# A change to a kernel

A Trainium2 kernel in Tile. Each change is traced through the code before it is run; then its result is given, and at the end why.

## The reference

~~~python
import math
import jax, jax.numpy as jnp
from jax import lax
import numpy as np
D_MODEL = 1024
BATCH = 1
SEQ = 512
DEPTH = 1
CHUNK = 64
Q_BLOCK = 128
N_MEM = 256
MIX_WIDTH = D_MODEL
FOX_WIDTH = MIX_WIDTH // 2
HGRN_WIDTH = MIX_WIDTH - FOX_WIDTH
FOX_HEAD_DIM = 64
FOX_HEADS = FOX_WIDTH // FOX_HEAD_DIM
HGRN_KEY_DIM = 128
HGRN_HEADS = HGRN_WIDTH // HGRN_KEY_DIM
HGRN_VAL_DIM = HGRN_WIDTH // HGRN_HEADS
X_HEADS = 4
X_HEAD_DIM = D_MODEL // X_HEADS
D_FF = 4 * D_MODEL
EPS = 1e-6
SPLITS = (FOX_WIDTH, FOX_WIDTH, FOX_WIDTH, FOX_HEADS, HGRN_WIDTH, HGRN_WIDTH, HGRN_WIDTH, HGRN_WIDTH)
IN_COLS = sum(SPLITS)
kernel_name = "hymba_fox_hgrn2_memory_block"
def rmsnorm(x, g):
    xf = x.astype(jnp.float32)
    y = xf * lax.rsqrt(jnp.mean(xf * xf, axis=-1, keepdims=True) + EPS)
    return (y * g.astype(jnp.float32)).astype(x.dtype)
def fox_attention(q, k, v, log_f):
    b_, h_, s_, d_ = q.shape
    nb = s_ // Q_BLOCK
    scale = 1.0 / math.sqrt(d_)
    F = jnp.cumsum(log_f, axis=-1)
    qb = q.reshape(b_, h_, nb, Q_BLOCK, d_).transpose(2, 0, 1, 3, 4)
    Fb = F.reshape(b_, h_, nb, Q_BLOCK).transpose(2, 0, 1, 3)
    pos = jnp.arange(s_, dtype=jnp.int32).reshape(nb, Q_BLOCK)
    key_pos = jnp.arange(s_, dtype=jnp.int32)
    def block(args):
        qi, Fi, pi = args
        s = jnp.einsum('bhqd,bhkd->bhqk', qi, k).astype(jnp.float32) * scale
        s = s + Fi[..., None] - F[:, :, None, :]
        mask = pi[:, None] >= key_pos[None, :]
        s = jnp.where(mask, s, -jnp.inf)
        p = jax.nn.softmax(s, axis=-1)
        return jnp.einsum('bhqk,bhkd->bhqd', p.astype(v.dtype), v)
    out = lax.map(block, (qb, Fb, pos))
    return out.transpose(1, 2, 0, 3, 4).reshape(b_, h_, s_, d_)
def hgrn2_chunkwise(q, f_logit, i, lb):
    b_, s_, _ = q.shape
    n_c = s_ // CHUNK
    def heads(t, d):
        return t.astype(jnp.float32).reshape(b_, n_c, CHUNK, HGRN_HEADS, d).transpose(1, 0, 3, 2, 4)
    lbh = lb.astype(jnp.float32).reshape(HGRN_HEADS, 1, HGRN_KEY_DIM)
    f = lbh + (1.0 - lbh) * jax.nn.sigmoid(heads(f_logit, HGRN_KEY_DIM))
    kk = 1.0 - f
    g = jnp.log(f)
    qq = jax.nn.silu(heads(q, HGRN_KEY_DIM))
    ii = heads(i, HGRN_VAL_DIM)
    causal = jnp.tril(jnp.ones((CHUNK, CHUNK), dtype=bool))
    def step(state, inp):
        qc, kc, ic, gc = inp
        bcum = jnp.cumsum(gc, axis=2)
        diff = bcum[:, :, :, None, :] - bcum[:, :, None, :, :]
        decay = jnp.exp(jnp.where(causal[:, :, None], diff, -jnp.inf))
        attn = jnp.einsum('bhtd,bhsd,bhtsd->bhts', qc, kc, decay)
        intra = jnp.einsum('bhts,bhsv->bhtv', attn, ic)
        inter = jnp.einsum('bhtd,bhdv->bhtv', qc * jnp.exp(bcum), state)
        b_last = bcum[:, :, -1]
        k_dec = kc * jnp.exp(b_last[:, :, None, :] - bcum)
        new_state = jnp.exp(b_last)[..., None] * state + jnp.einsum('bhsd,bhsv->bhdv', k_dec, ic)
        return new_state, intra + inter
    s0 = jnp.zeros((b_, HGRN_HEADS, HGRN_KEY_DIM, HGRN_VAL_DIM), jnp.float32)
    _, outs = lax.scan(step, s0, (qq, kk, ii, g))
    return outs.transpose(1, 0, 3, 2, 4).reshape(b_, s_, HGRN_HEADS, HGRN_VAL_DIM)
def memory_cross_attention(h, mem_n, w_q, w_kv, w_o):
    b_, s_, _ = h.shape
    m_ = mem_n.shape[1]
    q = (h @ w_q).reshape(b_, s_, X_HEADS, X_HEAD_DIM)
    kv = mem_n @ w_kv
    k, v = jnp.split(kv, 2, axis=-1)
    k = k.reshape(b_, m_, X_HEADS, X_HEAD_DIM)
    v = v.reshape(b_, m_, X_HEADS, X_HEAD_DIM)
    s = jnp.einsum('bshd,bmhd->bhsm', q, k).astype(jnp.float32) / math.sqrt(X_HEAD_DIM)
    p = jax.nn.softmax(s, axis=-1)
    o = jnp.einsum('bhsm,bmhd->bshd', p.astype(v.dtype), v).reshape(b_, s_, D_MODEL)
    return o @ w_o
def setup_inputs(seed: int = 0) -> dict:
    key = jax.random.key(seed)
    ks = jax.random.split(key, 20)
    nrm = lambda k, shape, s: jax.random.normal(k, shape, jnp.float32) * s
    gain = lambda k, shape: 1.0 + 0.02 * jax.random.normal(k, shape, jnp.float32)
    return {
        "x": nrm(ks[0], (BATCH, SEQ, D_MODEL), 1.0),
        "mem": nrm(ks[1], (BATCH, N_MEM, D_MODEL), 1.0),
        "norm_mix_g": gain(ks[2], (DEPTH, D_MODEL)),
        "w_in": nrm(ks[3], (DEPTH, D_MODEL, IN_COLS), D_MODEL ** -0.5),
        "fox_f_bias": 1.0 + 0.1 * jax.random.normal(ks[4], (DEPTH, FOX_HEADS), jnp.float32),
        "hgrn_lb_logits": nrm(ks[5], (DEPTH + 1, HGRN_WIDTH), 0.1),
        "hgrn_norm_g": gain(ks[6], (DEPTH, HGRN_VAL_DIM)),
        "w_out": nrm(ks[7], (DEPTH, MIX_WIDTH, D_MODEL), MIX_WIDTH ** -0.5),
        "norm_x_g": gain(ks[8], (DEPTH, D_MODEL)),
        "norm_mem_g": gain(ks[9], (DEPTH, D_MODEL)),
        "w_xq": nrm(ks[10], (DEPTH, D_MODEL, D_MODEL), D_MODEL ** -0.5),
        "w_xkv": nrm(ks[11], (DEPTH, D_MODEL, 2 * D_MODEL), D_MODEL ** -0.5),
        "w_xo": nrm(ks[12], (DEPTH, D_MODEL, D_MODEL), D_MODEL ** -0.5),
        "norm_ff_g": gain(ks[13], (DEPTH, D_MODEL)),
        "w1": nrm(ks[14], (DEPTH, D_MODEL, D_FF), D_MODEL ** -0.5),
        "w2": nrm(ks[15], (DEPTH, D_FF, D_MODEL), D_FF ** -0.5),
        "final_norm_g": gain(ks[16], (D_MODEL,)),
    }
def reference(x, mem, norm_mix_g, w_in, fox_f_bias, hgrn_lb_logits, hgrn_norm_g, w_out,
              norm_x_g, norm_mem_g, w_xq, w_xkv, w_xo, norm_ff_g, w1, w2, final_norm_g):
    b_, s_, _ = x.shape
    lbs = jnp.cumsum(jax.nn.softmax(hgrn_lb_logits.astype(jnp.float32), axis=0), axis=0)
    split_idx = list(np.cumsum(SPLITS)[:-1])
    h = x
    for l in range(DEPTH):
        hn = rmsnorm(h, norm_mix_g[l])
        proj = hn @ w_in[l]
        fq, fk, fv, ff, gq, gf, gi, gg = jnp.split(proj, split_idx, axis=-1)
        to_heads = lambda t: t.reshape(b_, s_, FOX_HEADS, FOX_HEAD_DIM).transpose(0, 2, 1, 3)
        log_f = jax.nn.log_sigmoid((ff + fox_f_bias[l]).astype(jnp.float32)).transpose(0, 2, 1)
        fox_out = fox_attention(to_heads(fq), to_heads(fk), to_heads(fv), log_f)
        fox_out = fox_out.transpose(0, 2, 1, 3).reshape(b_, s_, FOX_WIDTH)
        rec = hgrn2_chunkwise(gq, gf, gi, lbs[l])
        rec = rmsnorm(rec, hgrn_norm_g[l]) * jax.nn.silu(
            gg.astype(jnp.float32).reshape(b_, s_, HGRN_HEADS, HGRN_VAL_DIM))
        rec = rec.reshape(b_, s_, HGRN_WIDTH).astype(h.dtype)
        h = h + jnp.concatenate([fox_out, rec], axis=-1) @ w_out[l]
        mem_n = rmsnorm(mem, norm_mem_g[l])
        h = h + memory_cross_attention(rmsnorm(h, norm_x_g[l]), mem_n, w_xq[l], w_xkv[l], w_xo[l])
        u = rmsnorm(h, norm_ff_g[l]) @ w1[l]
        h = h + jnp.square(jax.nn.relu(u)) @ w2[l]
    return rmsnorm(h, final_norm_g)
_drawn_inputs = setup_inputs
def setup_inputs(seed=0):
    import zlib
    import numpy as np
    out = dict(_drawn_inputs(seed))
    spreads = {}
    factors = {'norm_mix_g': 3.644,
     'fox_f_bias': 2.781,
     'hgrn_lb_logits': 8.0,
     'hgrn_norm_g': 6.769,
     'norm_x_g': 8.0,
     'norm_mem_g': 8.0,
     'norm_ff_g': 11.574,
     'final_norm_g': 8.212}
    for name, (base, spread) in spreads.items():
        noise = np.random.default_rng([zlib.crc32(name.encode()), seed]).standard_normal(out[name].shape)
        drawn = base * np.exp(spread * noise) if base else spread * noise
        out[name] = __import__('jax').numpy.asarray(drawn.astype(out[name].dtype))
    for name, factor in factors.items():
        out[name] = (out[name] * factor).astype(out[name].dtype)
    return out
~~~

## The kernel

This version passes the check below. Parts that the changes do not touch are left out, as marked.

~~~python
from collections import deque
from contextlib import ExitStack, nullcontext
import concourse.bass as bass
import concourse.tile as tile
from concourse import mybir
from concourse._compat import with_exitstack
from concourse.masks import make_identity
F32 = mybir.dt.float32
R = mybir.dt.float32r
U8 = mybir.dt.uint8
AF = mybir.ActivationFunctionType
ALU = mybir.AluOpType
AX = mybir.AxisListType
P = 128
S = 512
NT = S // P
D = 1024
KC = D // P
M = 256
WT = 256
# ... lines 21 to 23 left out
HG = 512
EPS = 1e-6
H1, H2, B0 = 1.0, 1.6, 3.0
GF = 5
WARM, WARM2 = 7, 4
P1, P2, P3, P4, PW = 20, 20, 20, 10, -20
MT, NF = 3, 2
F1, F2, F3, F4, B1 = 1.6, 2.7, 1.5, 1.0, 2.0
FX = (4.4, 4.4, 5.4, 5.4), (3.3, 3.9, 4.5, 5.1)
X1, X2, X3, X4 = 1.5, 2.0, 1.5, 2.0
# ... lines 34 to 41 stand in the diff
    tc: tile.TileContext,
    x: bass.AP,
    mem: bass.AP,
    norm_mix_g: bass.AP,
    w_in: bass.AP,
    fox_f_bias: bass.AP,
    hgrn_lb_logits: bass.AP,
    hgrn_norm_g: bass.AP,
# ... lines 50 to 60 left out
):
    nc = tc.nc
    te, ve, ac, gp = nc.tensor, nc.vector, nc.scalar, nc.gpsimd
    x, mem, w_in, w_out = x[0], mem[0], w_in[0], w_out[0]
    w_xq, w_xkv, w_xo, w1, w2 = w_xq[0], w_xkv[0], w_xo[0], w1[0], w2[0]
    out = out[0]
    cp = ctx.enter_context(tc.tile_pool(name="cp", bufs=1))
    wrp = ctx.enter_context(tc.tile_pool(name="wrp", bufs=2))
    whp = ctx.enter_context(tc.tile_pool(name="whp", bufs=4))
    wlp = ctx.enter_context(tc.tile_pool(name="wlp", bufs=4))
    ap_ = ctx.enter_context(tc.tile_pool(name="ap", bufs=4))
# ... lines 72 to 78 left out
    drp = ctx.enter_context(tc.tile_pool(name="drp", bufs=1, space=bass.MemoryType.DRAM))
# ... lines 80 to 83 left out
    def act_tile(name):
        return ap_.tile([P, KC, S], R, tag="act", name=name)
    def s4(shape, name, dt=F32):
        return s4p.tile([P] + shape, dt, tag="s4", name=name)
    def k4(shape, name, dt=F32):
        return k4p.tile([P] + shape, dt, tag="k4", name=name)
# ... lines 90 to 95 left out
    def sm(n, name):
        if n > 8:
            return s3p.tile([P, n], F32, tag="s3", name=name, padded_shape=[P, 32])
        return smp.tile([P, n], F32, tag="sm", name=name, padded_shape=[P, 8])
    def mm(name, shape=(S,)):
        return mmp.tile([P] + list(shape), F32, tag="mm", name=name)
    def pvt(name):
        return pvp.tile([P, S], F32, tag="pv", name=name)
# ... lines 104 to 107 left out
    def f(a):
        return a.bitcast(F32)
    def panel(w, n0):
        return [(slice(0, WT), w[:, n0 : n0 + WT].rearrange("(k p) n -> p k n", p=P))]
    def wide(w, *n0s):
        n = S // len(n0s)
        return [
            [(slice(i * n, (i + 1) * n), w[k0 * P : (k0 + 4) * P, n0 : n0 + n].rearrange("(k p) n -> p k n", p=P)) for i, n0 in enumerate(n0s)]
# ... lines 116 to 125 stand in the diff
            (slice(0, P), w_in[:, p * P : (p + 1) * P].rearrange("(k p) n -> p k n", p=P)),
            (slice(P, 2 * P), w_in[:, 512 + p * P : 512 + (p + 1) * P].rearrange("(k p) n -> p k n", p=P)),
        ]
    specs += [pair(0), pair(1), panel(w_in, 1024 + WT), pair(2), *wide(w_xkv, D), pair(3), *wide(w_xkv, D + S)]
    LATE = len(specs)
    for j in range(4):
        specs.append(panel(w_xkv, j * WT))
    for w in (w_out, w_xq, w_xo):
        for j in range(4):
            specs.append(panel(w, j * WT))
    NG = DFF // HG
    stream = []
    state = {"used": 0, "halves": 0}
    copies, copied = deque(), set()
    UW, UK = WT + FH, KC // 2
    def new_parts(shape, name):
        pad = [P, UK * (UW + FH)]
        hi = whp.tile([P, shape[0] * shape[1]], R, tag="wh", name=f"wh{name}", padded_shape=pad)
        lo = wlp.tile([P, shape[0] * shape[1]], R, tag="wl", name=f"wl{name}", padded_shape=pad)
        return [t.rearrange("p (k n) -> p k n", k=shape[0]) for t in (hi, lo)]
    def split_of(hi, lo, raw):
        def split(what="hl"):
            at = None
            if "h" in what:
                at = ac.activation(hi, raw, AF.Copy)
            if "v" in what:
                ve.tensor_copy(hi, raw)
            if "l" in what:
                at_lo = ve.tensor_tensor(lo, raw, f(hi), ALU.subtract)
                return at or at_lo
            return at
        return split
    def load_unit(name, spec, ks, parts=1, between=None):
        nw = max(sl.stop for sl, _ in spec)
        uk = ks.stop - ks.start
        hi, lo = new_parts([uk, nw], name)
        state["halves"] += 1
        if len(stream) >= LATE and state["halves"] % 3 == 0:
# ... lines 164 to 169 left out
        for q in range(parts):
            qs, src_ks = slice(q * nk, (q + 1) * nk), slice(ks.start + q * nk, ks.start + (q + 1) * nk)
            for sl, src in spec:
                nc.sync.dma_start(raw_[:, qs, sl], src[:, src_ks, :])
            if between is not None:
                between(q)
            for _ in range(next((n for at, n in reversed(COPIES.items()) if len(stream) >= at), 0)):
                if copies:
                    tc.keep_in_program_order(copies.popleft()())
            splits.append(split_of(hi[:, qs, :], lo[:, qs, :], raw_[:, qs, :]))
        return (hi, lo), splits
    def load_next(parts=2, between=None):
        i = len(stream)
        if i >= len(specs):
# ... lines 184 to 191 left out
        stream.append(tuple([u[x] for u in units] for x in range(2)))
        return splits
    def next_panel():
        while len(stream) < min(state["used"] + 2, len(specs)):
            for split in load_next():
                with ahead(PW):
                    split()
        r = stream[state["used"]]
        state["used"] += 1
        return r
# ... lines 202 to 206 left out
    def gemm_fm(ps, wt, col, ahi, alo, n=S, order=range(KC), begun=False):
        whi, wlo = wt
        sl = slice(col, col + P)
        for n_, k in enumerate(order):
            hi, lo = chunk(ahi, k, slice(0, n)), chunk(alo, k, slice(0, n))
# ... lines 212 to 214 left out
            at = te.matmul(ps, wl, hi, start=False, stop=k == order[-1])
            yield presum.tick(3 * n / 2400, at)
    def gemm_tm(ps, wt, ahi, alo, tb, nk=KC):
        whi, wlo = wt
        sl = slice(tb * P, (tb + 1) * P)
        for k in range(nk):
            hi, lo = chunk(ahi, k, sl), chunk(alo, k, sl)
# ... lines 222 to 225 left out
            at = te.matmul(ps, lo, wh, start=False, stop=k == nk - 1)
            yield presum.tick(3 * n / 2400, at)
    def gemm_wide(pss, ahi, alo, done):
        for half in range(2):
            whi, wlo = next_panel()
            for u in range(2):
                for tb, ps in enumerate(pss):
                    sl = slice(tb * P, (tb + 1) * P)
                    for kk in range(2):
                        k = 4 * half + 2 * u + kk
                        hi, lo = chunk(ahi, k, sl), chunk(alo, k, sl)
                        te.matmul(ps, hi, whi[u][:, kk, :], start=k == 0, stop=False)
                        te.matmul(ps, hi, wlo[u][:, kk, :], start=False, stop=False)
                        at = te.matmul(ps, lo, whi[u][:, kk, :], start=False, stop=k == KC - 1)
# ... lines 240 to 244 left out
    class Fill:
# ... lines 246 to 248 left out
        def add(self, gen, name=None):
            self.q.append((gen, name))
        def step(self):
            gen, _ = self.q[0]
# ... lines 253 to 270 left out
    fill = Fill()
    def run_now(gen):
        for _ in gen:
# ... lines 274 to 280 left out
    def load_x(g, n=WT):
        gs = slice(g, g + n)
        nc.sync.dma_start(xt[:, :, gs], x[:, gs].rearrange("(t p) n -> p t n", p=P))
    def more_x(q):
        if q == 0:
            load_x(P, P)
        if q < 3:
            load_x((q + 1) * WT)
# ... lines 289 to 291 left out
    act0 = sm(1, "act0")
    ac.activation(act0, zero[:, 0:1], AF.Identity)
    first = load_next(4, more_x)
    rows = t2("rows", F32, (P,))[0:33, :]
    for r, src in ((0, norm_x_g), (8, norm_mem_g), (16, norm_ff_g)):
        nc.sync.dma_start(rows[r : r + 8, :], src[0].rearrange("(k p) -> k p", p=P))
    nc.sync.dma_start(rows[24:25, :], hgrn_norm_g)
    nc.sync.dma_start(rows[25:33, :], hgrn_lb_logits.rearrange("r (k p) -> (r k) p", p=P))
    warm = pvt("warm")
    for _ in range(WARM):
# ... lines 302 to 306 left out
    def rstd_of(ms, n, name, r=None):
        e = sm(n, name + "e")
        gp.tensor_scalar(e, ms, 1.0, EPS, op0=ALU.mult, op1=ALU.add)
        if r is None:
            r = sm(n, name)
        gp.tensor_tensor(r, e, mhalf[:, 0:n], op=ALU.pow)
        return r
    def norm_rows(t, name):
        ms = sm(2, name + "m")
        for i in range(2):
            junk = t2(f"{name}j{i}")
            ac.activation(junk, t[:, i * S : (i + 1) * S], AF.Square, scale=1.0 / 32.0, accum_out=ms[:, i : i + 1])
        ve.tensor_tensor(ms[:, 0:1], ms[:, 0:1], ms[:, 1:2], ALU.add)
        r = rstd_of(ms[:, 0:1], 1, name + "r")
        ve.tensor_scalar(t, t, r, None, op0=ALU.mult)
    mlev = (1, 2, 4, 8, 16, 32, 64)
    mku = cp.tile([P, 2, 6, 32], U8, name="mku")
    for half in range(2):
        mkf = t2(f"mkf{half}", F32, (6, 64))
        gp.memset(mkf, 1.0)
        for li, m in enumerate(mlev[:-1]):
            v = mkf[:, li, :].rearrange("p (b m) -> p b m", m=m)
            nb = 64 // m
            o = half * m
            gp.affine_select(out=v, in_=v, compare_op=ALU.is_ge, fill=0.0, base=-o, pattern=[[-2 * m, nb], [0, m]], channel_multiplier=1)
            gp.affine_select(out=v, in_=v, compare_op=ALU.is_ge, fill=0.0, base=o + m - 1, pattern=[[2 * m, nb], [0, m]], channel_multiplier=-1)
        gp.tensor_tensor(mkf[:, :, 0:32], mkf[:, :, 0:32], mkf[:, :, 32:64], op=ALU.add)
        gp.tensor_copy(mku[:, half], mkf[:, :, 0:32])
    id64 = cp.tile([P, 64], F32, name="id64")
    gp.tensor_tensor(id64, ident[:, 0:64], ident[:, 64:128], op=ALU.add)
# ... lines 337 to 342 stand in the diff
    def block1(g, rc):
        r, c = int(rc[0]), int(rc[1])
        n0 = g * HG + c * WT
        return w1[r * S : (r + 1) * S, n0 : n0 + WT].rearrange("(k p) n -> p k n", p=P)
    def block2(g, rc):
        r, c = int(rc[0]), int(rc[1])
        k0 = g * HG + r * 2 * P
        return w2[k0 : k0 + 2 * P, c * S : (c + 1) * S].rearrange("(k p) n -> p k n", p=P)
    wsum = {}
    def sum_jobs(kind, g):
        block, shape = (block1, [P, UK, WT]) if kind == "u" else (block2, [P, 2, S])
        for name in SUMS:
            wsum[kind, g, name] = drp.tile(shape, F32, name=f"ws{kind}{g}{name}")
        def first(name):
            dma = nc.sync.dma_start(wsum[kind, g, name], block(g, SUMS[name][0]))
            copied.add((kind, g, name))
            return dma
        def sums():
            for name, (_, b) in SUMS.items():
                while (kind, g, name) not in copied:
                    copies.popleft()()
                src = wsum[kind, g, b] if b in SUMS else block(g, b)
                more = {"max_dma_last_dim": 2048} if b in SUMS else {}
                yield gp.dma_start(wsum[kind, g, name], src, accum_op=ALU.add, **more)
        return [lambda name=name: first(name) for name in SUMS], sums()
    class Presum:
        def __init__(self):
            self.jobs, self.spent, self.next, self.at = deque(), 0.0, PACE[0][0], None
        def emit(self):
            while self.jobs:
# ... lines 373 to 377 left out
                tc.add_manual_dep(dma.ins, self.at.ins.name, sync, reason="presum")
                if self.spent >= PACE[-1][0]:
                    tc.keep_in_program_order(dma)
# ... lines 381 to 383 left out
        def tick(self, us, at):
            self.spent, self.at = self.spent + us, at
            while self.jobs and self.spent >= self.next:
                gap = next(gap for begin, gap in reversed(PACE) if self.next >= begin)
                if gap is None:
                    self.next = min(begin for begin, _ in PACE if begin > self.next)
                    continue
                self.emit()
                self.next += gap
# ... lines 393 to 398 stand in the diff
        sets.append(sum_jobs("d", g))
    for i in range(0, len(sets), 2):
# ... lines 401 to 407 stand in the diff
    le = cp.tile([P, 2, 4], F32, name="le")
    lb, oml = cp.tile([P, 4], F32, name="lb"), cp.tile([P, 4], F32, name="oml")
    xps = {}
    def x_T(c):
        xps[c] = (tr, sc, pvt)[(0, 0, 1, 1, 2, 0, 0, 1)[c]](f"xn{c}")
        for tb in range(NT):
            te.transpose(xps[c][:, tb * P : (tb + 1) * P], xt[:, tb, c * P : (c + 1) * P], ident)
    def x_hi(c):
        ac.activation(hn_hi[:, c, :], xps[c], AF.Identity, scale=g_mix[:, c : c + 1])
# ... lines 417 to 432 stand in the diff
            ac.activation(junk, xt[:, tb, :], AF.Square, scale=1.0 / 32.0, accum_out=ms0[:, tb : tb + 1])
        else:
            ve.tensor_tensor_reduce(out=junk, in0=xt[:, tb, :], in1=xt[:, tb, :], scale=1.0 / D, scalar=0.0, op0=ALU.mult, op1=ALU.add, accum_out=ms0[:, tb : tb + 1])
    gmp = pvt("gmp")[:, 0:KC]
    te.transpose(gmp, gmr, ident[0:KC, 0:KC])
    g_mix = cp.tile([P, KC], F32, name="g_mix")
    with tc.manual_schedule(engines={mybir.EngineType.Activation, mybir.EngineType.DVE}):
        ve.tensor_copy(g_mix, gmp)
        x_T(0)
        warm = mm("warm2")
        for _ in range(WARM2):
# ... lines 444 to 448 left out
        wt0 = stream[0]
        state["used"] = 1
        gfps = [mm(f"gf{i}") for i in range(2)]
# ... lines 452 to 454 left out
        first_rows(wt0[0], hn_hi, True)
# ... lines 456 to 458 left out
        first_rows(wt0[0], hn_lo, False)
        first_rows(wt0[1], hn_hi, False)
        gfg = [gemm_fm(gfps[i], wt0, i * P, hn_hi, hn_lo, order=range(1, KC), begun=True) for i in range(2)]
        second = []
        def l_soft():
# ... lines 464 to 467 left out
            ve.tensor_tensor(le, gv[:, 25:33].rearrange("p (r k) -> p r k", r=2), lmx.unsqueeze(1).to_broadcast([P, 2, 4]), ALU.subtract)
# ... lines 469 to 473 left out
        jobs = (
            (first[1],),
            (lambda: x_park(0), lambda: x_park(1), first[2]),
            (first[3], lambda: second.extend(load_next())),
# ... lines 478 to 483 left out
        for c in range(KC):
            for g in gfg if c else ():
                next(g)
            if c + 2 < KC:
# ... lines 488 to 492 left out
        for g in gfg:
            assert next(g, None) is None
        x_park(7)
        wt1 = stream[1]
        state["used"] = 2
        third = load_next()
        gfps.append(mm("gf2"))
        gf2 = gemm_fm(gfps[2], wt1, 0, hn_hi, hn_lo)
        for _ in range(GF):
            next(gf2)
        r0t = cp.tile([P, 2, NT], F32, name="r0")
        r0, r16 = r0t[:, 0, :], r0t[:, 1, :]
        rstd_of(ms0, NT, "r0", r0)
        fb = cp.tile([P, FH], F32, name="fb")
        gp.tensor_copy(fb[:, 0:NT], r0)
        gp.dma_start(fb, fox_f_bias[0].partition_broadcast(P))
        pb = sc("rbc")
        for tb in range(NT):
            te.matmul(pb[:, tb * P : (tb + 1) * P], r0[:, tb : tb + 1].to_broadcast([P, P]), ident, start=True, stop=True)
# ... lines 512 to 514 left out
        gfps.append(mm("gf3"))
        gf3 = gemm_fm(gfps[3], wt1, P, hn_hi, hn_lo)
        Fg, Mv, Sa, Ag = [], [], [], []
        for hp in range(2):
            Fg.append(s4([2, S], f"F{hp}"))
            Mv.append(s4([2, S], f"mov{hp}"))
            Sa.append(s4([2, S], f"sta{hp}"))
# ... lines 522 to 529 left out
        def forget(h):
            F_ = Fg[h // 2][:, h % 2, :]
            ac.activation(F_, sg[h], AF.Identity, scale=oml[:, h : h + 1], bias=lb[:, h : h + 1])
            ac.activation(kt_(h), F_, AF.Identity, scale=-1.0, bias=1.0)
# ... lines 534 to 536 left out
        gate(1)
        x_park(5)
        third[0]()
        third[1]()
        run_now(gf3)
        gate(2)
        for h in range(3):
            forget(h)
# ... lines 545 to 552 stand in the diff
            run_now(gemm_fm(ps, wt, j * P, hn_hi, hn_lo))
            ve.tensor_tensor(qt_(h), ps, rbc, ALU.mult)
            ac.activation(qt_(h), qt_(h), AF.Silu)
    def proj_tm(dst, n0, func, name):
        wt = next_panel()
        for tp in range(2):
            ps = mm(f"{name}{n0}{tp}", (2, WT))
            for j in range(2):
                yield from gemm_tm(ps[:, j, :], wt, hn_hi, hn_lo, 2 * tp + j)
            for j in range(2):
                tb = 2 * tp + j
                ac.activation(dst(tb, n0), ps[:, j, :], func, scale=r0[:, tb : tb + 1])
    def proj_wide(dsts, func, name):
        pss = [mm(f"{name}{tb}") for tb in range(NT - 1)] + [pvt(f"{name}3")]
        n = S // len(dsts)
        def done(tb, ps):
            for i, dst in enumerate(dsts):
                ac.activation(dst(tb), ps[:, i * n : (i + 1) * n], func, scale=r0[:, tb : tb + 1])
        yield from gemm_wide(pss, hn_hi, hn_lo, done)
    iv = [s4([2, S], f"iv{t}") for t in range(2)]
    gg = []
# ... lines 574 to 600 stand in the diff
        dgs = []
        for h in (2 * hp, 2 * hp + 1):
            dgs.append(sc(f"dg{h}", (4, 64)))
            for c in range(NT):
                for o in (0, 64):
                    cs = slice(c * P + o, c * P + o + 64)
                    te.matmul(dgs[-1][o : o + 64, c, :], kt_(h)[:, cs], qt_(h)[:, cs], start=True, stop=True)
        for j in range(2):
            h = 2 * hp + j
            ve.tensor_tensor(Ac[hp][:, 4 * j : 4 * j + 4, :], dgs[j], id64.unsqueeze(1).to_broadcast([P, 4, 64]), ALU.mult)
            gp.tensor_tensor(qt_(h), qt_(h), Fg[hp][:, j, :], op=ALU.mult)
        fill.run(2 * F1)
    Ft = cp.tile([P, NT, FH], F32, name="Ft")
    Fd = drp.tile([FH, S], F32, name="Fd")
    pre, lf = sm(32, "pre"), sm(32, "lf")
    def gates():
        za = sm(32, "za")
        ac.activation(za, z, AF.Abs)
        ac.activation(za, za, AF.Exp, scale=-1.0)
        ac.activation(za, za, AF.Ln, bias=1.0)
        ve.scalar_tensor_tensor(lf, z, 0.0, za, op0=ALU.min, op1=ALU.subtract)
        ve.tensor_copy(pre[:, 0:8], lf[:, 0:8])
        for tb in range(1, NT - 1):
# ... lines 624 to 630 left out
    def gate_rows():
        pFr = tr("pFr")
        for tb in range(NT):
# ... lines 634 to 639 left out
    def mixes(m):
        out_ = []
        for hp in range(2):
            mix = t2(f"mix{hp}{m}", F32, (NT, P))
            mv_ = halves(mix.rearrange("p c t -> p (c t)"), m)
            ac.activation(mv_[:, :, 0, :], halves(kt_(2 * hp), m)[:, :, 0, :], AF.Copy)
            ac.activation(mv_[:, :, 1, :], halves(qt_(2 * hp + 1), m)[:, :, 1, :], AF.Copy)
# ... lines 647 to 649 left out
    for li, m in enumerate(mlev):
        if li == 3:
            fill.until("ff")
# ... lines 653 to 658 left out
        for hp in range(2):
# ... lines 660 to 668 left out
        for hp, ps in enumerate(lvs):
# ... lines 670 to 703 left out
    def fox_proj(p):
        wt = next_panel()
        fq[p] = [q2(f"q{p}{j}") for j in range(2)]
        ts = t4(f"qk{p}")
        ps = mm(f"pq{p}")
        yield from gemm_fm(ps, wt, 0, hn_hi, hn_lo)
        t = ts[:, 0:S]
        ve.scalar_tensor_tensor(t, ps, 0.125, rbc, op0=ALU.mult, op1=ALU.mult)
        for j in range(2):
            r, r2 = slice(64 * j, 64 * j + 64), slice(64 - 64 * j, 128 - 64 * j)
            ac.activation(fq[p][j][r, :], t[r, :], AF.Copy)
            ve.tensor_tensor(fq[p][j][r2, :], t[r, :], f(fq[p][j][r, :]), ALU.subtract)
        kh, kl = k4([2, S], f"kh{p}", R), k4([2, S], f"kl{p}", R)
# ... lines 717 to 719 left out
        ps = mm(f"pk{p}")
        yield from gemm_fm(ps, wt, P, hn_hi, hn_lo)
        t = ts[:, S:D]
        at_k[p] = ve.tensor_tensor(t, ps, rbc, ALU.mult)
        keys_behind()
        for j in range(2):
            r, r2 = slice(64 * j, 64 * j + 64), slice(64 - 64 * j, 128 - 64 * j)
            ac.activation(kh[r, j, :], t[r, :], AF.Copy)
            ac.activation(kh[r2, j, :], t[r, :], AF.Copy)
            ve.tensor_tensor(kl[r, j, :], t[r, :], f(kh[r, j, :]), ALU.subtract)
    fill.add(fox_proj(0), "proj0")
    fill.until("gg")
    act1 = sm(1, "act1")
    ac.activation(act1, gg[1][:, 1, S - 1 :], AF.Exp, scale=0.0)
    fill.run(F3)
    for hp in range(2):
        pa = tr(f"pa{hp}", (NT, P))
        for c in range(NT):
            te.transpose(pa[:, c, :], Ag[hp][:, 4 + c, :], ident)
        ac.activation(Ag[hp][:, 4:8, :], pa, AF.Copy)
# ... lines 740 to 743 left out
        for h in (2 * p, 2 * p + 1):
            fF[h] = t2(f"nF{h}")
            gp.dma_start(fF[h], Fd[h, :].partition_broadcast(P))
    mt = []
    def load_mem(t):
        m_ = s4([D], f"mt{t}")
        gp.dma_start(m_, mem[t * P : (t + 1) * P, :])
# ... lines 751 to 757 stand in the diff
        cs = slice(c * P, (c + 1) * P)
        pr = tr(f"pr{c}", (4, P))
        for h in range(4):
            te.transpose(pr[:, h, :], rec[:, h, :], ident)
        ac.activation(mx_hi[:, 4:8, cs], pr, AF.Identity, scale=g_h)
        ve.scalar_tensor_tensor(mx_lo[:, 4:8, cs], pr, g_h, f(mx_hi[:, 4:8, cs]), op0=ALU.mult, op1=ALU.subtract)
    def k_T(c):
# ... lines 765 to 770 left out
        else:
            ac.activation(kts[c], pk, AF.Copy)
# ... lines 773 to 775 left out
    fill.until("iv")
    for c in range(NT):
        cs = slice(c * P, (c + 1) * P)
        it = iv[c // 2][:, c % 2, :].rearrange("p (h v) -> p h v", v=P)
        gt = gg[c // 2][:, c % 2, :].rearrange("p (h v) -> p h v", v=P)
# ... lines 781 to 785 left out
        if c < NT - 1:
# ... lines 787 to 789 left out
            if c < NT - 2:
# ... lines 791 to 801 left out
        with ahead(P1):
            hs = sm(4, f"hs{c}")
            for h in range(4):
                j = t2(f"hj{c}{h}", F32, (P,))
                ac.activation(j, po[:, h, :], AF.Square, scale=128.0 ** -0.5, accum_out=hs[:, h : h + 1])
            hr = rstd_of(hs, 4, f"hr{c}")
# ... lines 808 to 811 left out
        if c == NT - 2:
# ... lines 813 to 823 left out
        ps = mm(f"mnt{c0}", (2, M))
# ... lines 825 to 831 left out
    def mem_v(j):
# ... lines 833 to 836 left out
        def done(t, ps):
            ac.activation(xvh[t][:, js], ps, AF.Copy)
            ve.tensor_tensor(xvl[t][:, js], ps, f(xvh[t][:, js]), ALU.subtract)
        yield from gemm_wide([mm(f"xv{j}{t}") for t in range(2)], me_hi, me_lo, done)
    def mem_k(j):
        wt = next_panel()
        kT = k4([2, 2, M], f"kT{j}", R)
        whi, wlo = wt
        for i in range(2):
            ps, sl = mm(f"xk{j}{i}", (2, M)), slice(i * P, (i + 1) * P)
            for k in range(KC):
                both = me[k // 2][:, :, k % 2, :]
                te.matmul(ps, chunk(whi, k, sl), both, start=k == 0, stop=False, skip_group_check=True)
                at = te.matmul(ps[:, 0, :], chunk(wlo, k, sl), both[:, 0, :], start=False, stop=k == KC - 1, skip_group_check=True)
# ... lines 851 to 860 left out
    def fox_bias(u):
        p, tb, j = u
# ... lines 863 to 865 left out
        ts_ = slice(tb * P, n)
        gp.tensor_scalar(bi[:, 0:n], fF[h][:, 0:n], -1.0, Ft[:, tb, h : h + 1], op0=ALU.mult, op1=ALU.add)
        gp.affine_select(out=bi[:, ts_], in_=bi[:, ts_], compare_op=ALU.is_ge, fill=NEG, base=0, pattern=[[-1, P]], channel_multiplier=1)
    def fox_scores(p, tb):
        n = (tb + 1) * P
        ts_ = slice(tb * P, n)
# ... lines 872 to 877 left out
    def fox_softmax(u, ps):
        p, tb, j = u
        h, n = 2 * p + j, (tb + 1) * P
        with ahead(P3):
# ... lines 882 to 887 left out
            at = ve.tensor_scalar(b, b, den, None, op0=ALU.mult)
# ... lines 889 to 893 left out
        p, tb, j = u
# ... lines 895 to 905 left out
    def fox_out(p, tb):
# ... lines 907 to 909 left out
        ts_ = slice(tb * P, (tb + 1) * P)
# ... lines 911 to 975 left out
    def residual(src_hi, src_lo, g, dst_hi, dst_lo, name, ssq, order, nlast, after=None, hooks={}, open_end=False):
# ... lines 977 to 1014 left out
        for tb in range(NT):
# ... lines 1016 to 1021 left out
    _, wo_rest = residual(mx_hi, mx_lo, g_x, x1_hi, x1_lo, "wo", ssq1, (4, 5, 6, 7, 0, 1, 2, 3), 1)
# ... lines 1023 to 1040 left out
    def x_scores(h, tp):
        ps = sc(f"xs{h}{tp}", (2, M))
        for j in range(2):
            ts_ = slice((2 * tp + j) * P, (2 * tp + j + 1) * P)
# ... lines 1045 to 1085 left out
        ps = tr(f"ht{c}")
        for tb in range(NT):
# ... lines 1088 to 1090 left out
        for tb in range(NT):
# ... lines 1092 to 1123 left out
    HS = S // 2
# ... lines 1125 to 1130 left out
    QUAD = {"1": "00", "2": "10", "3": "11"}
# ... lines 1132 to 1140 left out
    def add_unit(key, shape):
        kind, g, part = key[:3]
# ... lines 1143 to 1145 left out
        def load():
# ... lines 1147 to 1153 left out
            if part in SUMS:
                src = wsum[kind, g, part]
            else:
                src = block(g, QUAD[part])
# ... lines 1158 to 1179 left out
    def add_first(part):
        name = f"u0{part}"
        rc = {"1": "00", "2": "10", "5": "01", "6": "11"}.get(part)
# ... lines 1183 to 1198 left out
    def split_first(part, what="hl"):
# ... lines 1200 to 1209 left out
        for part in SPLITS:
# ... lines 1211 to 1215 left out
    def unit(*key):
# ... lines 1217 to 1219 left out
        at = order.index(key)
# ... lines 1221 to 1224 left out
        if key[0] == "u" and key[2] in ("5", "6"):
            at = at - 1 if key[2] == "5" else at
# ... lines 1227 to 1231 left out
    def square(ps, out_, sign=1.0):
        ac.activation(out_, ps, AF.Relu, scale=sign)
# ... lines 1234 to 1240 left out
    def mlp_up7(g):
        qa, qb = (k4([2, S], f"sq{g}{j}") for j in range(2))
        sqs[g, 0], sqs[g, 1] = qa, qb
        h1, h2 = slice(0, HS), slice(HS, S)
        bank = {}
        for name in PRODUCTS if g else FIRST:
# ... lines 1247 to 1252 left out
            whi, wlo = unit("u", g, name)
            xh, xl = xsum[name]
            for k in range(UK):
                for i in range(2):
                    ws, begin = slice(i * P, (i + 1) * P), name in ("15" if g else "125") and k == 0 and i == 0
                    te.matmul(ps[:, i, :], whi[:, k, ws], xh[:, k, :], start=begin, stop=False, skip_group_check=True)
                    te.matmul(ps[:, i, :], whi[:, k, ws], xl[:, k, :], start=False, stop=False, skip_group_check=True)
                    at = te.matmul(ps[:, i, :], wlo[:, k, ws], xh[:, k, :], start=False, stop=k == UK - 1, skip_group_check=True)
# ... lines 1261 to 1285 left out
    h1, h2 = slice(0, HS), slice(HS, S)
# ... lines 1287 to 1302 left out
    def x_blocks():
        def part(t, k, h):
# ... lines 1305 to 1311 left out
    def x_hi_of(n, ks=slice(0, UK)):
# ... lines 1313 to 1316 left out
    def x_lo_of(n):
        d = xd[n]
        hi, lo = xsum[n]
# ... lines 1320 to 1323 left out
    def hidden_sums(g):
        qa, qb = sqs[g, 0], sqs[g, 1]
        A1a, A1b, A2a, A2b = qa[:, :, 0:HS], qb[:, :, 0:HS], qa[:, :, HS:S], qb[:, :, HS:S]
# ... lines 1327 to 1336 left out
    def behind_w4(at, n):
        order_only = mybir.DependencyInfo(mybir.DependencyClass.NoSync, mybir.DependencyReason.DATA)
        tc.add_manual_dep(at.ins, at_w4[n].ins.name, order_only, reason="first group first")
    def hidden_part(g, name):
        src = comb[g][name]
        hb = s4([2, 2, HS], f"hb{g}{name}", R)
        sign = -1.0 if name == "6" else 1.0
        at = ac.activation(hb[:, 0], src, AF.Copy, scale=sign)
# ... lines 1345 to 1370 left out
    def mlp_down(gs):
        end = gs[-1] == NG - 1
        banks = {}
        for name in CLOSING if end else PRODUCTS:
# ... lines 1375 to 1379 left out
            for g, t in [(g, t) for t in range(2) for g in gs] if rows_first else [(g, t) for g in gs for t in range(2)]:
                whi, wlo = unit("d", g, name)
# ... lines 1382 to 1386 left out
                ts_ = slice(t * P, (t + 1) * P)
                for k in range(2):
                    hi, lo = hb[:, 0, k, ts_], hb[:, 1, k, ts_]
                    begin = first_ and g == gs[0] and k == 0
                    te.matmul(ps, hi, whi[:, k, :], start=begin, stop=False, skip_group_check=True)
                    te.matmul(ps, hi, wlo[:, k, :], start=False, stop=False, skip_group_check=True)
                    at = te.matmul(ps, lo, whi[:, k, :], start=False, stop=k == 1, skip_group_check=True)
# ... lines 1394 to 1401 left out
                for rows, half, sign in goes:
                    at = add_to(ps, rows, half, t, sign)
                    if rows_first and t == 0:
                        order_only = mybir.DependencyInfo(mybir.DependencyClass.NoSync, mybir.DependencyReason.DATA)
                        tc.add_manual_dep(at.ins, at_lo[0].ins.name, order_only, reason="last low half first")
# ... lines 1407 to 1412 left out
    def last_product(gs, banks):
        name = CLOSING[-1]
        def steps(g, t, cols):
            (whi, wlo), hb = unit("d", g, name), hbs[g, name]
            for k in range(2):
                hi, lo = (hb[:, x, k, t * P : (t + 1) * P] for x in range(2))
# ... lines 1419 to 1423 left out
        with tc.manual_schedule(engines={mybir.EngineType.Activation, mybir.EngineType.DVE}):
# ... lines 1425 to 1427 left out
            h0, h1 = slice(0, HS), slice(HS, S)
            z0, z1 = mm("Z0")[:, 0:HS], mm("Z1")[:, 0:HS]
            for tb, (half, o, r_) in enumerate(deferred):
                scale_a(tb, o, r_)
                at = scale_b(tb, half, o, r_)
                order_only = mybir.DependencyInfo(mybir.DependencyClass.NoSync, mybir.DependencyReason.DATA)
                tc.add_manual_dep(at.ins, at_u0[0].ins.name, order_only, reason="product 4 first")
# ... lines 1435 to 1458 left out
        ve.tensor_tensor_reduce(out=o, in0=a, in1=a, scale=1.0 / D, scalar=v0, op0=ALU.mult, op1=ALU.add, accum_out=v)
# ... lines 1460 to 1465 left out
    def scale_a(tb, o, r):
        _, cs, ag = fin[tb]
# ... lines 1468 to 1471 left out
    def scale_b(tb, half, o, r, src=None):
        cs = slice(half * S, (half + 1) * S)
        src = acc[tb][:, cs] if src is None else src
# ... lines 1475 to 1480 left out
        if tb not in fin:
# ... lines 1482 to 1490 left out
        gp.tensor_tensor(e, e, fin[tb][0], op=ALU.add)
        row_scale(r, e)
        deferred.append((half, o, r))
    for part in FIRST:
# ... lines 1495 to 1561 left out
        for c, ps in zip((KC - 2, KC - 1), toks):
# ... lines 1563 to 1569 left out
        for _ in ups:
# ... lines 1571 to 1574 left out
    def scale_rows():
        for tb in range(NT):
            ms, junk = ms2[:, tb : tb + 1], k4([D], f"sj{tb}")
            if tb % 2 == 0:
                at = ac.activation(junk, acc[tb], AF.Square, scale=1.0 / 32.0, accum_out=ms)
            else:
                at = ve.tensor_tensor_reduce(out=junk, in0=acc[tb], in1=acc[tb], scale=1.0 / D, scalar=0.0, op0=ALU.mult, op1=ALU.add, accum_out=ms)
# ... lines 1582 to 1585 left out
        gp.tensor_scalar(e2, ms2, 1.0, EPS, op0=ALU.mult, op1=ALU.add)
        gp.tensor_tensor(eps3, e2, e2, op=ALU.mult)
        gp.tensor_scalar(eps3, eps3, EPS, 0.0, op0=ALU.mult, op1=ALU.add)
        for tb in range(NT):
# ... lines 1590 to 1594 left out
        for n, _ in enumerate(mlp_up7(g)):
# ... lines 1596 to 1603 left out
    for _ in mlp_down((NG - 2, NG - 1)):
# ... lines 1605 to 1627 left out
~~~

## The check

Each version is built for the chip and then run in the instruction-level simulator with its race detector on. The run must end, and the outputs must be finite and agree with the reference within bounds. A version can fail by a data race, a semaphore race, a deadlock, NaN or inf, wrong values, a read of memory that it has not written, or a refusal by the build. The simulator fills memory that was never written with NaN and refuses most reads of bytes that still belong to an earlier tile. Tile gives a tile its slot at its first write; tiles of one tag take their slots in the order in which the code first writes them, while other ready work may be reordered; a deadlock over slots is found when the kernel is built.

## Change 1, to the kernel above

~~~diff
--- before.py
+++ after.py
@@ -34,8 +34,8 @@
 NEG = -3.0e38
 SEVEN = (1, 2, 3, 4, 5, 6, 7)
 RAWS, HB, LOADS = 5, 4, 8
-COPIES = {7: 2, 16: 1, 17: 0, 21: 1}
-PACE = (183.0, 4.7), (306.0, 11.5)
+COPIES = {2: 2, 4: 0, 10: 2, 19: 1, 20: 0, 24: 1}
+PACE = (178.0, 4.7), (301.0, 11.5)
 @with_exitstack
 def emit(
     ctx: ExitStack,
@@ -116,10 +116,16 @@
             for k0 in (0, 4)
         ]
     specs = []
-    for n0 in (2056, 2312, 1544, 1800, 2568):
+    for n0 in (2056, 2312, 1544, 1800, 1024):
         specs.append(panel(w_in, n0))
-    specs += wide(w_in, 3080)
-    specs += wide(w_in, 2824, 1024)
+    GSUMS = {"5": ("00", "01"), "7": ("01", "11"), "6": ("11", "5"), "4": ("10", "6")}
+    GORDER = ("1", "5", "6", "3", "7", "2", "4")
+    def block0(rc):
+        r, c = int(rc[0]), int(rc[1])
+        return w_in[r * S : (r + 1) * S, 2568 + c * S : 2568 + (c + 1) * S].rearrange("(k p) n -> p k n", p=P)
+    gsum = {name: drp.tile([P, 4, S], F32, name=f"wsg{name}") for name in GSUMS}
+    for name in GORDER:
+        specs.append([(slice(0, S), gsum[name] if name in GSUMS else block0({"1": "00", "2": "10", "3": "11"}[name]))])
     specs[4].append((slice(WT, WT + FH), w_in[:, 1536:1544].rearrange("(k p) n -> p k n", p=P)))
     def pair(p):
         return [
@@ -337,6 +343,8 @@
     tri = cp.tile([P, 2, P], F32, name="tri")
     gp.memset(tri, 1.0)
     gp.affine_select(out=tri[:, 0, :], in_=tri[:, 0, :], compare_op=ALU.is_ge, fill=0.0, base=0, pattern=[[1, P]], channel_multiplier=-1)
+    park = ap_.tile([P, KC, S], F32, tag="act", name="park")
+    parked = set()
     hn_hi, hn_lo = act_tile("hn_hi"), act_tile("hn_lo")
     xTd = drp.tile([4, P, 2, S], F32, name="xTd")
     SUMS = {"5": ("00", "01"), "7": ("01", "11"), "6": ("11", "5")}
@@ -393,6 +401,14 @@
             return us
     presum = Presum()
     sets = []
+    for name, (a, _) in GSUMS.items():
+        for ks in (slice(0, 2), slice(2, 4)):
+            copies.append(lambda name=name, a=a, ks=ks: nc.sync.dma_start(gsum[name][:, ks, :], block0(a)[:, ks, :]))
+    def gate_sums_w():
+        for name, (_, b) in GSUMS.items():
+            for ks in (slice(0, 2), slice(2, 4)):
+                src, more = (gsum[b][:, ks, :], {"max_dma_last_dim": 2048}) if b in GSUMS else (block0(b)[:, ks, :], {})
+                tc.keep_in_program_order(gp.dma_start(gsum[name][:, ks, :], src, accum_op=ALU.add, **more))
     for g in range(DFF // HG):
         if g + 1 in SEVEN:
             sets.append(sum_jobs("u", g + 1))
@@ -401,7 +417,6 @@
         for some in zip(*(c for c, _ in sets[i : i + 2])):
             copies.extend(some)
     presum.jobs.extend(j for _, j in sets)
-    park = {}
     ms0 = sm(NT, "ms0")
     gv = cp.tile([P, 33], F32, name="gv")
     lmx, lden = sm(4, "lmx"), sm(4, "lden")
@@ -417,16 +432,14 @@
     def x_lo(c):
         ve.scalar_tensor_tensor(hn_lo[:, c, :], xps[c], g_mix[:, c : c + 1], f(hn_hi[:, c, :]), op0=ALU.mult, op1=ALU.subtract)
     def x_park(c):
-        part, new_ = c // 2, c // 2 not in park
-        if new_:
-            park[part] = s4([2, S], f"xT{part}")
-        dst = park[part][:, c % 2, :]
+        part, dst = c // 2, park[:, c, :]
         if c % 2 == 0:
             ac.activation(dst, xps[c], AF.Copy)
         else:
             ve.tensor_copy(dst, xps[c])
-        if not new_:
-            gp.dma_start(xTd[part], park[part])
+        parked.add(c)
+        if c ^ 1 in parked:
+            gp.dma_start(xTd[part], park[:, 2 * part : 2 * part + 2, :])
     def x_sq(tb):
         junk = s4([D], f"x0j{tb}")
         if tb < 2:
@@ -545,8 +558,37 @@
     g_x, g_mem, g_ff, g_h = gv[:, 0:8], gv[:, 8:16], gv[:, 16:24], gv[:, 24:25]
     gate(3)
     forget(3)
+    gate_sums_w()
+    mx_hi = act_tile("mx_hi")
+    nr0 = sm(NT, "nr0")
+    ve.tensor_scalar(nr0, r0, -1.0, None, op0=ALU.mult)
+    hsum, hdif = {}, {}
+    h1, h2 = slice(0, WT), slice(WT, S)
+    def token_sums():
+        for c in range(KC):
+            ac.activation(park[:, c, :], park[:, c, :], AF.Identity, scale=g_mix[:, c : c + 1])
+        A1a, A2a, A1b, A2b = (park[:, ks, h] for ks in (slice(0, 4), slice(4, 8)) for h in (h1, h2))
+        for name in "5637":
+            hdif[name] = k4([4, WT], f"hd{name}")
+        ve.tensor_tensor(hdif["5"], A2b, A2a, ALU.subtract)
+        ve.tensor_tensor(hdif["6"], hdif["5"], A1a, ALU.add)
+        ve.tensor_tensor(hdif["3"], hdif["6"], A1b, ALU.subtract)
+        ve.tensor_tensor(hdif["7"], A1a, A2a, ALU.subtract)
+    def token_parts():
+        hs = [t.rearrange("p k (h n) -> p (k h) n", h=2) for t in (mx_hi, mx_lo)]
+        for i, name in enumerate("5637"):
+            hi, lo = hsum[name] = [t[:, 4 * i : 4 * i + 4, :] for t in hs]
+            sign = -1.0 if name == "6" else 1.0
+            ac.activation(hi, hdif[name], AF.Copy, scale=sign)
+            ve.scalar_tensor_tensor(lo, hdif[name], sign, f(hi), op0=ALU.mult, op1=ALU.subtract)
+        for name, ks, h in (("1", slice(0, 4), h1), ("2", slice(4, 8), h1), ("4", slice(4, 8), h2)):
+            hsum[name] = hn_hi[:, ks, h], hn_lo[:, ks, h]
     for hp in range(2):
         wt = next_panel()
+        if hp == 1:
+            token_sums()
+            mx_lo = act_tile("mx_lo")
+            token_parts()
         for j in range(2):
             h = 2 * hp + j
             ps = mm(f"gq{h}")
@@ -574,27 +616,64 @@
     fvt = []
     z = sm(32, "z")
     z3 = z.rearrange("p (t h) -> p t h", h=FH)
-    def proj_if():
+    def proj_ff():
         wt = next_panel()
+        dst = new_fv()
         for tb in range(NT):
             ps = mm(f"gi0{tb}", (WT + FH,))
             yield from gemm_tm(ps, wt, hn_hi, hn_lo, tb)
-            ac.activation(iv[tb // 2][:, tb % 2, 0:WT], ps[:, 0:WT], AF.Identity, scale=r0[:, tb : tb + 1])
+            ac.activation(dst(tb), ps[:, 0:WT], AF.Identity, scale=r0[:, tb : tb + 1])
             ve.scalar_tensor_tensor(z3[:, tb, :], ps[:, WT : WT + FH], r0[:, tb : tb + 1], fb, op0=ALU.mult, op1=ALU.add)
     def new(lst, name):
         lst.extend((k4 if name == "gg" else s4)([2, S], f"{name}{t}") for t in range(2))
         return
         yield
-    fill.add(proj_if(), "ff")
-    fill.add(new(gg, "gg"))
-    fill.add(proj_wide([lambda tb: gg[tb // 2][:, tb % 2, :]], AF.Silu, "gg"), "gg")
     def new_fv():
         t = s4([NT, WT], f"fv{len(fvt)}")
         fvt.append(t)
         return lambda tb, n0=0: t[:, tb, :]
-    def proj_iv():
-        yield from proj_wide([lambda tb: iv[tb // 2][:, tb % 2, WT:S], new_fv()], AF.Identity, "gi")
-    fill.add(proj_iv(), "iv")
+    U, W = [], []
+    def seven(names):
+        def tok(ts, tb):
+            return ts[tb // 2][:, tb % 2, :]
+        def done(name, t, ps):
+            if name == "1":
+                ac.activation(tok(iv, t), ps, AF.Identity, scale=r0[:, t : t + 1])
+            elif name == "2":
+                ve.scalar_tensor_tensor(tok(iv, t), ps, r0[:, t : t + 1], tok(iv, t), op0=ALU.mult, op1=ALU.add)
+            elif name == "4":
+                ac.activation(tok(iv, 2 + t), ps, AF.Identity, scale=r0[:, 2 + t : 3 + t])
+            elif name in "56":
+                ac.activation(tok(gg, t + (2 if name == "5" else 0)), ps, AF.Copy)
+            else:
+                tb = t + (2 if name == "7" else 0)
+                g_ = tok(gg, tb)
+                ve.tensor_tensor(g_, ps, g_, ALU.add)
+                ac.activation(g_, g_, AF.Silu, scale=nr0[:, tb : tb + 1])
+        for name in names:
+            if name == "1":
+                U.extend(mm(f"gU{t}") for t in range(2))
+            elif name == "5":
+                W.extend((mm("gW0"), pvt("gW1")))
+            pss = U if name in "1674" else W
+            whi, wlo = next_panel()
+            xh, xl = hsum[name]
+            for u in range(2):
+                for t, ps in enumerate(pss):
+                    ts_ = slice(t * P, (t + 1) * P)
+                    for kk in range(2):
+                        k = 2 * u + kk
+                        hi, lo, begin, end = xh[:, k, ts_], xl[:, k, ts_], name in "125" and k == 0, k == 3
+                        te.matmul(ps, hi, whi[u][:, kk, :], start=begin, stop=False, skip_group_check=True)
+                        te.matmul(ps, hi, wlo[u][:, kk, :], start=False, stop=False, skip_group_check=True)
+                        at = te.matmul(ps, lo, whi[u][:, kk, :], start=False, stop=end, skip_group_check=True)
+                        yield presum.tick(3 * S / 2400, at)
+                    if u == 1:
+                        done(name, t, ps)
+    fill.add(proj_ff(), "ff")
+    fill.add(new(gg, "gg"))
+    fill.add(seven(GORDER[:5]), "gg")
+    fill.add(seven(GORDER[5:]), "iv")
     Ac = []
     for hp in range(2):
         Ac.append(t2(f"Ac{hp}", F32, (8, 64)))
@@ -751,7 +830,6 @@
         norm_rows(m_, f"m{t}")
         mt.append(m_)
     load_mem(0)
-    mx_hi, mx_lo = act_tile("mx_hi"), act_tile("mx_lo")
     St = None
     pending = None
     def to_mix(c, rec):
~~~

### Trace

1. Hunks in order.
 - `COPIES` and `PACE` get new thresholds.
 - `specs` becomes five panels plus seven units of [P, 4, 512]. Four of these come from new DRAM tiles `gsum`.
 - `park` becomes one tile of tag "act", with the set `parked`.
 - Eight gate copies go to the head of `copies`. `gate_sums_w` adds second operands with `accum_op` on the gpsimd queue.
 - The old `park` dict goes, and `x_park` writes `park[:, c, :]`.
 - After `forget(3)` come the call `gate_sums_w()`, `mx_hi`, `nr0`, `token_sums` and `token_parts`. `mx_lo` is made at hp 1.
 - `proj_if`, `proj_wide` for gg and `proj_iv` give way to `proj_ff` and `seven`, with PSUM lists `U` and `W`.
 - The late `mx_hi, mx_lo` line goes.

2. Columns. gq starts at 1544, gf at 2056, gi at 2568 and gg at 3080. `block0` with c=0 gives gi and with c=1 gives gg. Panel 4 is now 1024..1280 (v, first half) plus ff at 1536:1544, and `proj_ff` writes `fvt[0]` and `z3` from it. That matches.

3. Is the algebra right? Weights: G5=B00+B01, G7=B01+B11, G6=B11+G5, G4=B10+G6. Tokens: 5 is A2b-A2a, 6 is minus (A2b-A2a+A1a), 3 is A2b-A2a+A1a-A1b, 7 is A1a-A2a.
 - P1+P6+P5+P3: the A2 terms cancel and -A1a·B01 - A1b·B11 is left. That is minus gg for the first tokens, and `scale=nr0` restores the sign.
 - P1+P6+P7+P5 = -(A2a·B01 + A2b·B11). Sign restored likewise.
 - P1+P2 is gi for the first tokens. P1+P6+P7+P4 = A2a·B00 + A2b·B10.
 The generator expression orders the park slices A1a, A2a, A1b, A2b, as unpacked. The scheme is exact if `gsum` holds those four sums.

4. Do the PSUM groups carry over? `begin` is true only at k=0 of 1, 2 and 5. U then accumulates 1, 6, 7, 4. W runs 5 and 3, and restarts at 2 after `done("3")` has read it. Each tile is a full [P, 512] bank. The Trainium skill's PSUM page has a first matmul clear its bank's bits and permits synchronised reads inside a group. Each `done` instruction has at most one PSUM input; its other tensor is in SBUF. Legal.

5. Act slots, `bufs=4`. Once the slot of `xt` is free, park, hn_hi, hn_lo and mx_hi make four; mx_lo is fifth. It is first written in `token_parts`, coded after the last park read in `token_sums`, so the slot can come free. `hs` gives 16 rows of 256, and names 5, 6, 3, 7 take four each. `to_mix` overwrites those of 3 and 7 after `fill.until("gg")`, whose products consumed them. `c ^ 1 in parked` parses as (c^1) in parked. The in-place g_mix scaling comes after the xTd DMAs in code, which is a tracked write-after-read.

6. Who writes `gsum` before the accumulating DMAs? Per name, the first operand comes only from the eight lambdas in `copies`, ordered "5","5","7","7","6","6","4","4". Up to the call of `gate_sums_w` they are popped only inside `load_unit` (by `COPIES` and `len(stream)`) or in `sums()`, by its `while ... not in copied`. `gate_sums_w` has no such loop, so pops before its call must total eight.

7. Count the pops. `stream.append` follows the units, so load i runs with len(stream)=i.
 - Load 0 (`first`): no key reached, 0.
 - Load 1 (`second`): 0.
 - Load 2 (`third`): key 2, so 2 per part. The code calls only `third[0]` and `third[1]`, while `first`, asked for four parts, is used as `first[1]`..`first[3]`. So the default is two parts: 4 pops, covering "5" and "7".
 - Load 3: 2 per part, another 4 pops, covering "6" and "4".
 - Load 4: key 4, none.
 The total of eight needs load 3.

8. Where is load 3? After `third = load_next()` the stream holds 3 with `state["used"] = 2`. The next printed load is `wt = next_panel()` at hp 0, where `len(stream) < used + 2 = 4` triggers load 3. That line stands after `gate_sums_w()`. From `third[0]()` to `forget(3)` everything is printed and loads nothing. Lines 512 to 514, 522 to 529 and 534 to 536 are left out. No name or state update in print points to a load there.

9. Run `gate_sums_w` with four copies done. "5" += B01 and "7" += B11 work on written tiles. "6": `gp.dma_start(gsum["6"][:, 0:2, :], gsum["5"]..., accum_op=ALU.add)` targets a DRAM tile that nothing has written. The DMA page of the Trainium skill says an accumulate reads its destination, so it reads unwritten bytes. "4" does the same, with "6" as source. Tile orders by code order, so no later copy can be made to go first. Load 3 then copies B11 over "6" and B10 over "4". The weight loads would find B11 in place of B00+B01+B11, which is finite and wrong for products 6 and 4.

10. Are `gsum` loads otherwise behind the sums? Spec 6 ("5") loads when `used` is 5, far later. That part holds.

11. PSUM slots. U and W hold three mm tiles and one pvt, as many as `proj_wide` held, but now through to product 2. The pool sizes and some users are left out, so this stays open and cannot outrank step 9.

12. Weighing. The arithmetic, slots and flags hold. The fault met first is the accumulate into `gsum["6"]`, on every schedule, since it follows from code order. Wrong values would come behind it. Only an unseen fourth load before `gate_sums_w()` would remove it. The forecast is a read of never-written DRAM.

Verdict before the run: it reads memory that it has not written, or goes out of bounds (chance of passing: 27 in 100).

### Result

The version produced NaN or inf.

~~~text
NonfiniteError: wsg6_107 has 131072 nan elements, 100%
~~~

## Trying a fix

Step 9 found this: `wsg6_107` is `gsum["6"]`, and 131072 is 128·2·512, one two-row-block slice, all NaN. Load 3, which issues its first copies, stands behind `gate_sums_w()`. The sums must follow it; moving the call keeps the `COPIES` counts.

~~~diff
--- before.py
+++ after.py
@@ -559,5 +559,4 @@
     gate(3)
     forget(3)
-    gate_sums_w()
     mx_hi = act_tile("mx_hi")
     nr0 = sm(NT, "nr0")
@@ -586,4 +585,6 @@
     for hp in range(2):
         wt = next_panel()
+        if hp == 0:
+            gate_sums_w()
         if hp == 1:
             token_sums()
~~~

At hp 0 `next_panel()` runs load 3, so all eight gate copies precede the sums, and neither copy can overwrite a sum any more. The first load from `gsum` comes when `used` is 5, still later. The kept program order on the gpsimd queue moves behind load 3, which needs raw slots that earlier splits free. The s4, k4 and PSUM pool sizes are not printed, so a slot deadlock from the moved call remains the main risk. Chance of passing: 77 in 100.

The patched version passed the check.

The run confirms that the moved call removes the NaN and brings no slot deadlock, since the build would have found one; the patched version was not run on a chip. It cures the fault and keeps the change whole. "The sums must follow it" is too strong: a loop in `gate_sums_w` that pops the missing copies, as `sums()` has, would also do. The raw slots named in the forecast rest on left-out lines.

## Why change 1 failed

The deciding rule, from the DMA page of the Trainium skill, is that an accumulate reads its destination. The first operand has to stand before it in code order, since Tile takes that order as the program's meaning. Before the change these weights were loaded straight from `w_in`, and the `wsum` sums were protected by `while (kind, g, name) not in copied` in `sums()`. The gate sums got no such loop.

A chip would be harmed too (not run): garbage is added, then load 3's late copies leave "6" as B11 and "4" as B10, so products 6 and 4 use wrong weights.

The trace in hindsight. The forecast had the right fault, but its verdict named a read of unwritten memory where the check reported NaN or inf. Steps 6 to 9 decided it, and they hold.

Step 7 took two pop rounds per load from `third[0]` and `third[1]`, since part of `load_next` is left out; NaN first in `wsg6`, not `wsg5`, fits four pops. Step 8's doubt over left-out lines is settled: no load 3 came before the call. Step 11's PSUM doubt is settled, because the patched version keeps `U` and `W` and passes the build, where a deadlock over slots is found.

To carry over. When first operands are written by jobs popped from a queue on a load counter, and accumulating DMAs are emitted at a fixed place, count the pops up to that place and compare them with the jobs needed. A missing drain guard such as `while ... not in copied` makes that count the only protection.
